# A change to a kernel

A Trainium2 kernel in raw Bass. Each change is traced through the code before it is run; then its result is given, and at the end why.

## The inputs

From the reference program:

~~~python
D_MODEL = 1024
BATCH = 1
SEQ = 256
DEPTH = 2
GRID_W = 64
CTX_LEN = 256
ROPE_THETA = 10000.0
NORM_EPS = 1e-6
SUBLN_EPS = 1e-5
LN_EPS = 1e-5
Q_BLOCK = 128
A_GROUPS = 8
A_WIDTH = D_MODEL // 2
A_GROUP_DIM = A_WIDTH // A_GROUPS
A_CHUNK = 128
B_HEADS = 4
B_HEAD_DIM = 64
B_V_DIM = 2 * B_HEAD_DIM
B_WIDTH = B_HEADS * B_V_DIM
B_QK = B_HEADS * 2 * B_HEAD_DIM
EVEN_IN = 3 * A_WIDTH + 2 * B_QK + 2 * B_WIDTH
EVEN_MIX = A_WIDTH + B_WIDTH
EVEN_SPLITS = (A_WIDTH, 2 * A_WIDTH, 3 * A_WIDTH, 3 * A_WIDTH + B_QK,
               3 * A_WIDTH + 2 * B_QK, 3 * A_WIDTH + 2 * B_QK + B_WIDTH)
C_HEADS = 8
C_NOPE = 128
C_ROPE = 64
C_V = 128
C_Q_RANK = 256
C_KV_RANK = 128
C_WIDTH = C_HEADS * C_V
ODD_IN = C_Q_RANK + C_KV_RANK + C_ROPE + C_WIDTH
ODD_SPLITS = (C_Q_RANK, C_Q_RANK + C_KV_RANK, C_Q_RANK + C_KV_RANK + C_ROPE)
N_EVEN = (DEPTH + 1) // 2
N_ODD = DEPTH // 2
F32 = jnp.float32
GLA_HEADS = 4
GLA_VW = D_MODEL // 2
GLA_DV = GLA_VW // GLA_HEADS
GLA_LORA = 16
def setup_inputs(seed=0):
    out = dict(first_inputs(seed))
    for name, value in second_inputs(seed + 1).items():
        if name != "x":
            out[name + "_2"] = value
    return out
def setup_inputs(seed=0):
    import zlib
    import numpy as np
    out = dict(_drawn_inputs(seed))
    spreads = {}
    factors = {'norm_w': 4.775,
     'ada_b': 3.534,
     'a_bs': 7.172,
     'a_ln_w': 7.886,
     'a_ln_b': 8.0,
     'b_lq1': 4.838,
     'b_lk1': 2.781,
     'b_lq2': 200.0,
     'b_lk2': 4.395,
     'b_subln_w': 6.906,
     'c_q_norm_w': 8.0,
     'c_kv_norm_w': 8.0,
     'gla_a_b_2': 4.827,
     'gla_norm_g_2': 4.761,
     'rwkv_w2_2': 8.0,
     'rwkv_a0_2': 3.099,
     'rwkv_k_k_2': 3.323,
     'rwkv_lnx_g_2': 2.803,
     'rwkv_lnx_b_2': 4.949}
    for name, (base, spread) in spreads.items():
        noise = np.random.default_rng([zlib.crc32(name.encode()), seed]).standard_normal(out[name].shape)
        drawn = base * np.exp(spread * noise) if base else spread * noise
        out[name] = __import__('jax').numpy.asarray(drawn.astype(out[name].dtype))
    for name, factor in factors.items():
        out[name] = (out[name] * factor).astype(out[name].dtype)
    return out
~~~

## The kernel

This version passes the check below. Parts that the changes do not touch are left out, as marked.

~~~python
import math
from contextlib import ExitStack, contextmanager
import numpy as np
import concourse.bass as bass
from concourse import mybir
F32 = mybir.dt.float32
F32R = mybir.dt.float32r
BF16 = mybir.dt.bfloat16
U32 = mybir.dt.uint32
ALU = mybir.AluOpType
ACT = mybir.ActivationFunctionType
AX_X = mybir.AxisListType.X
# ... lines 13 to 17 left out
SLOT = 2048
SLOTS = 4
WB = SLOT // KC
# ... lines 21 to 26 left out
C_H, C_N, C_R, C_V, C_Q, C_KV = 8, 128, 64, 128, 256, 128
# ... lines 28 to 49 left out
def constants():
# ... lines 51 to 64 left out
    parts["cosA"], parts["sinA"] = tiles(c), tiles(s)
# ... lines 66 to 123 left out
class Core:
    def __init__(self, nc, ctx, dram):
# ... lines 126 to 133 left out
        self.drained = {"act": self.sem("act_drained"), "dve": self.sem("dve_drained")}
# ... lines 135 to 197 left out
class Fills:
# ... lines 199 to 210 left out
    def wait_free(self, pe, n):
        if n >= BANKS:
            owner, count = self.count[n - BANKS]
            pe.wait_ge(self.k.drained[owner], count)
    def wait_drained(self, eng, n):
        owner, count = self.count[n]
        eng.wait_ge(self.k.drained[owner], count)
# ... lines 218 to 222 left out
    def drain(self, n, ins):
        ins.then_inc(self.k.drained[self.owners[n]], 1)
# ... lines 225 to 276 left out
def project(k, x, tokens, widths, outs, store, owner, low_on="pool", norm=None, loads=(), beside=None):
# ... lines 278 to 280 left out
    with nc.Block() as block:
        k.begin()
        split = Split(k, widths)
        counts, seen = [], dict(k.ndrained)
        for b in range(n):
            for i in range(len(outs(b))):
                seen[owner(b, i)] += 1
            counts.append(dict(seen))
        k.ndrained.update(seen)
        if beside:
            beside.begin(counts, loaded, 16 * len(loads))
        @block.tensor
        def _(pe):
            if norm:
                norm.tensor(pe)
            for b in range(n):
                if b >= 2:
                    for name in ("act", "dve"):
                        pe.wait_ge(k.drained[name], counts[b - 2][name])
# ... lines 300 to 321 left out
        def program(name, eng):
# ... lines 323 to 325 left out
            for b in range(-1, n):
# ... lines 327 to 333 left out
                if b >= 0 and name != "pool":
                    for i in range(len(outs(b))):
                        if owner(b, i) == name:
                            split.wait_done(eng, PARTS * b + PARTS - 1)
                            store(name, eng, b, i, k.bank[4 * (b % 2) + i]).then_inc(k.drained[name], 1)
# ... lines 339 to 360 left out
def plan_columns(k, w, c0, c1):
    for c in range(c0, c1, WB):
        n = min(WB, c1 - c)
        k.plan.append((w.rearrange("(k p) n -> p k n", p=P)[:, :, c:c + n], KC * n))
def setup(k):
# ... lines 366 to 370 left out
    with nc.Block() as block:
# ... lines 372 to 378 left out
        def _(act):
            o = CONST_AT["ident"][0]
            act.dma_start(k.ident[:, :], d["const"][:, o:o + P]).then_inc(loaded, 16)
            o = CONST_AT["ones"][0]
            act.dma_start(k.ones[:, :], d["const"][:, o:o + P]).then_inc(loaded, 16)
# ... lines 384 to 386 left out
def modulation(k, rms):
    nc = k.nc
    n = 24
    with k.room():
        cond = k.sb("silu_cond", [P, KC, 2])
        parts = k.sb("cond_parts", [P, KC, 4], F32R)
        rowed = k.sb("mod_rows", [4, n, WB])
        ready, turned = k.sem("cond_ready"), k.sem("mod_turned")
        with nc.Block() as block:
            k.begin()
            split = Split(k, [WB] * n)
# ... lines 398 to 409 left out
            def _(pe):
                pe.wait_ge(ready, 2)
                for b in range(n):
                    if 2 <= b < KC + 2:
                        rms.sum(pe, b - 2)
                    if b >= MOD_BANKS:
                        pe.wait_ge(k.drained["dve"], k.ndrained["dve"] + b - MOD_BANKS + 1)
                    for part in range(PARTS):
                        hi, lo = split.parts(pe, PARTS * b + part)
                        for c in range(KC // PARTS):
                            cc = KC // PARTS * part + c
                            pe.matmul(k.bank[b % MOD_BANKS][0:4, 0:WB], parts[:, cc, :], hi[:, c, :], start=(cc == 0), stop=False,
                                      skip_group_check=True)
                            mm = pe.matmul(k.bank[b % MOD_BANKS][0:2, 0:WB], parts[:, cc, 0:2], lo[:, c, :], start=False,
                                           stop=(cc == KC - 1), skip_group_check=True)
                        split.done(mm)
                for layer in range(2):
                    pe.wait_ge(k.drained["dve"], k.ndrained["dve"] + 12 * (layer + 1))
# ... lines 428 to 432 left out
            def _(dve):
# ... lines 434 to 436 left out
                for b in range(n + 1):
# ... lines 438 to 440 left out
                    if b >= 1:
# ... lines 442 to 444 left out
                        dve.tensor_copy(rowed[:, b - 1, :], k.bank[(b - 1) % MOD_BANKS][0:4, 0:WB]).then_inc(k.drained["dve"], 1)
# ... lines 446 to 536 left out
def project_out(k, src, tokens, update, name):
    per = 2 if tokens == T else 1
    outs = [("feature", [(0, P), (P, 2 * P)])] if per == 2 else [("feature", [(0, P)]), ("feature", [(P, 2 * P)])]
    project(k, src, tokens, [WB] * (D // WB), lambda b: outs,
# ... lines 541 to 587 left out
def rope_axial(eng, k, x, cos, sin, heads, tmp, S=None):
    S = S or k.pool
    xv = x.rearrange("p (h s e d) -> p (h s) e d", h=heads, s=2, e=2)
    tv = tmp.rearrange("p (h s e d) -> p (h s) e d", h=heads, s=2, e=2)
    x4 = x.rearrange("p (h s e d) -> p h s e d", h=heads, s=2, e=2)
    t4 = tmp.rearrange("p (h s e d) -> p h s e d", h=heads, s=2, e=2)
# ... lines 594 to 598 left out
    x3, t3 = x.rearrange("p (h d) -> p h d", h=heads), tmp.rearrange("p (h d) -> p h d", h=heads)
# ... lines 600 to 602 left out
def even_project(k, xn, proj, norm, beside, loads):
    kinds = ["gelu"] * 4 + ["silu"] * 2 + ["copy"] * 6 + ["silu"] * 2
    def store(name, eng, b, i, bank):
        func = {"gelu": ACT.Gelu, "silu": ACT.Silu, "copy": ACT.Copy}[kinds[b]]
        return copy(name, eng, proj[:, i, b * WB:b * WB + WB], bank[:, 0:WB], func)
    project(k, xn, TC, [WB] * 14, lambda b: [("token", m) for m in range(TC // P)], store,
            lambda b, i: "dve" if kinds[b] == "copy" else "act", norm=norm, beside=beside, loads=loads)
SPATIAL_AT = 7
class SpatialGating:
    def __init__(self, k, proj, wsT, row, const, mix, lam, rms):
        self.rms = rms
        self.k, self.proj, self.wsT, self.row, self.const, self.mix, self.lam = k, proj, wsT, row, const, mix, lam
        self.tmp = mix[:, 0, A_W:2 * A_W]
# ... lines 616 to 622 left out
    def begin(self, counts, loaded, n_loaded):
        self.counts, self.loaded, self.n_loaded = counts, loaded, n_loaded
    def half(self, m, s):
        return self.k.bank[4 * ((SPATIAL_AT + m) % 2) + s][:, WB:2 * WB].rearrange("p (g d) -> p g d", g=4)
# ... lines 627 to 643 left out
    def gpsimd(self, pool, b):
# ... lines 645 to 649 left out
        pool.wait_ge(k.drained["dve"], self.counts[9]["dve"])
        cos, sin = self.const("axcos")[:, m * B_D:m * B_D + B_D], self.const("axsin")[:, m * B_D:m * B_D + B_D]
        rope_axial(pool, k, self.proj[:, m, c0:c0 + 512], cos, sin, 2 * B_H, self.tmp)
        k.pool.settle(pool)
    def norm(self, dve, m):
        S, x = self.k.dve, self.vn[:, m % 2, :]
# ... lines 656 to 663 left out
        S, out = self.k.dve, self.mix[:, m, 0:A_W]
# ... lines 665 to 676 left out
    def vector(self, dve, b):
        k, S = self.k, self.k.dve
        if b == 4:
# ... lines 680 to 684 left out
            dve.wait_ge(k.drained["act"], self.counts[3]["act"])
# ... lines 686 to 697 left out
        if m == -1:
            self.norm(dve, 1)
            dve.wait_ge(k.drained["act"], self.counts[5]["act"])
# ... lines 701 to 928 left out
def odd_project(k, xn, cq, ckv, zT, norm):
# ... lines 930 to 938 left out
    project(k, xn, T, [WB, C_KV + C_R] + [WB] * 4, outs, store, lambda b, i: "dve" if b < 2 else "act", norm=norm)
def latent_norms(k, cq, ckv, row, const):
    nc = k.nc
    tmp = k.sb("odd_tmp", [P, C_Q])
    ss = k.sb("odd_ss", [P, 6])
    pooltmp = k.sb("krope_tmp", [P, C_R])
    with nc.Block() as block:
        k.begin()
        @block.gpsimd
        def _(pool):
            for m in range(4):
                kr = ckv[:, m, C_KV:C_KV + C_R]
                if m < 2:
                    rope_axial(pool, k, kr, const("axcos")[:, m * 64:m * 64 + 64], const("axsin")[:, m * 64:m * 64 + 64],
# ... lines 953 to 956 left out
        def _(dve):
            S = k.dve
            jobs = [(cq[:, m, :], "q_norm") for m in range(2)] + [(ckv[:, m, 0:C_KV], "kv_norm") for m in range(4)]
            for n, (x, w) in enumerate(jobs):
                width = x.shape[1]
                s = ss[:, n:n + 1]
                S.step(dve.tensor_tensor(tmp[:, 0:width], x, x, ALU.mult))
                S.settle(dve)
                S.step(dve.tensor_reduce(s, tmp[:, 0:width], AX_X, ALU.add))
# ... lines 966 to 1041 left out
def rotate_queries(k, qr, const):
    nc = k.nc
    tmp = k.sb("qrope_tmp", [P, 2, C_H * C_R])
    with nc.Block() as block:
        k.begin()
        def rotate(eng, S, m):
            rope_axial(eng, k, qr[:, m, :], const("axcos")[:, m * 64:m * 64 + 64], const("axsin")[:, m * 64:m * 64 + 64],
                       C_H, tmp[:, m, :], S)
# ... lines 1050 to 1071 left out
def first_block(k):
# ... lines 1073 to 1084 left out
    with k.room():
# ... lines 1086 to 1089 left out
        const = lambda name: consts[:, 0:128] if name == "axcos" else consts[:, 128:256]
        o = CONST_AT["axcos"][0]
        loads = [(rows[:, :], d["rows"].partition_broadcast(P)), (consts[:, :], d["const"][:, o:o + 256]), (wsT[:, :, :], d["a_wsT"])]
        nlam = k.sb("nlam", [P, 1])
        k.mod = k.sb("mod", [P, 2, 24, 2])
        with k.room():
# ... lines 1096 to 1098 left out
            with k.room():
                proj = k.sb("proj", [P, 4, 7 * A_W])
                with k.room():
                    xn = k.sb("xn_hi", [P, KC, TC], F32R), k.sb("xn_lo", [P, KC, TC], F32R)
                    rms.out = xn
                    even_project(k, xn, proj, rms, SpatialGating(k, proj, wsT, row, const, mix, nlam[:, :], rms), loads)
# ... lines 1105 to 1118 left out
        with k.room():
# ... lines 1120 to 1125 left out
            with k.room():
                latent_norms(k, cq, ckv, row, const)
# ... lines 1128 to 1138 left out
            with k.room():
                rotate_queries(k, qr, const)
# ... lines 1141 to 1201 left out
        k, S = self.k, self.k.dve
# ... lines 1203 to 1223 left out
def recurrent_project(k, b, loads):
# ... lines 1225 to 1234 left out
    def store(kind, eng, blk, i, bank):
        if blk < 2:
            return copy(kind, eng, b[("gq", "gk")[blk]], bank[:, :].rearrange("p (a t) -> p a t", a=2))
        if blk < 6:
            name = "gv" if blk < 4 else "gg"
            return copy(kind, eng, b[name][:, i, (blk % 2) * WB:(blk % 2) * WB + WB], bank[:, 0:WB], ACT.Silu if blk >= 4 else ACT.Copy)
# ... lines 1241 to 1247 left out
def recurrent_prepare(k, b, const):
# ... lines 1249 to 1267 left out
    with nc.Block() as block:
# ... lines 1269 to 1333 left out
        def _(dve):
# ... lines 1335 to 1357 left out
            for f in range(2):
                ins = dve.tensor_tensor_scan(b["gla"][:, f, :], const("within"), b["gla"][:, f, :], 0.0, ALU.mult, ALU.add)
# ... lines 1360 to 1375 left out
            for f in range(4):
                ins = dve.tensor_tensor_scan(b["cum"][:, f, :], const("within"), b["la"][:, f, :], 0.0, ALU.mult, ALU.add)
# ... lines 1378 to 1609 left out
                S.step(dve.tensor_tensor(b["S"][:, :, :], b["S"][:, :, :], spread(b["gdec"][:, :, last], 2, P), ALU.mult))
                S.settle(dve)
                dve.wait_ge(s3, 2 * c + 1)
                dve.tensor_tensor(b["S"][:, :, :], b["S"][:, :, :], k.bank[5][:, 0:2 * P].rearrange("p (f e) -> p f e", f=2),
                                  ALU.add).then_inc(s3_out, 1)
# ... lines 1615 to 1691 left out
def recurrent_layer(k):
    d = k.d
    c = lambda name: d["const"][:, CONST_AT[name][0]:CONST_AT[name][0] + CONST_AT[name][1]]
# ... lines 1695 to 1700 left out
    with k.room():
# ... lines 1702 to 1706 left out
        const = lambda name: cpart[:, P + 2:P + 2 + T]
# ... lines 1708 to 1712 left out
        with k.room():
# ... lines 1714 to 1722 left out
            with k.room():
# ... lines 1724 to 1741 left out
                with k.room():
                    recurrent_prepare(k, b, const)
# ... lines 1744 to 1763 left out
            load(k, "rows2", [(rows, d["rows"][n0:n1].partition_broadcast(P))])
            with k.room():
                recurrent_finish(k, b, row, mix)
        mixT = k.sb("mixT2_hi", [P, KC, T], F32R), k.sb("mixT2_lo", [P, KC, T], F32R)
        jobs = [([mix[:, m, 512 * g + P * f:512 * g + P * f + P] for f in range(4)],
                 tuple(x[:, 4 * g:4 * g + 4, m * P:m * P + P] for x in mixT)) for g in range(2) for m in range(2)]
        to_feature_major(k, jobs, "recurrent_mix", True)
        project_out(k, mixT, T, to_residual(k), "recurrent")
DSA_BLOCKS = [I_D + I_H] + [WB] * 2 + [2 * S_D] + [WB] * 4
def sparse_project(k, b, norm, loads, beside):
    def store(name, eng, blk, m, bank):
        if blk == 0:
            dst = b["kw"][:, m, 0:I_D + I_H]
        elif blk < 3:
            dst = b["qi"][:, m, (blk - 1) * WB:(blk - 1) * WB + WB]
        elif blk == 3:
            dst = b["kv"][:, m, :]
        else:
            dst = b["q"][:, m, (blk - 4) * WB:(blk - 4) * WB + WB]
        return copy(name, eng, dst, bank[:, 0:DSA_BLOCKS[blk]])
    project(k, (k.xh, k.xl), T, DSA_BLOCKS, lambda blk: [("token", 0), ("token", 1)], store,
            lambda blk, m: "dve" if blk < 4 else "act", norm=norm, loads=loads, beside=beside)
def rotate_halves(eng, S, x, heads, cos, sin, tmp, done):
    half = cos.shape[1]
    x3 = x.rearrange("p (g e) -> p g e", e=half)
    t3 = tmp[:, 0:heads * 2 * half].rearrange("p (g e) -> p g e", e=half)
    x4 = x.rearrange("p (h s e) -> p h s e", s=2, e=half)
    t4 = tmp[:, 0:heads * 2 * half].rearrange("p (h s e) -> p h s e", s=2, e=half)
    S.step(eng.tensor_tensor(t3, x3, spread(sin, 1, 2 * heads), ALU.mult))
    S.settle(eng)
    S.step(eng.tensor_tensor(x3, x3, spread(cos, 1, 2 * heads), ALU.mult))
    S.settle(eng)
    eng.tensor_tensor(x4[:, :, 0, :], x4[:, :, 0, :], t4[:, :, 1, :], ALU.subtract).then_inc(done, 1)
    eng.tensor_tensor(x4[:, :, 1, :], x4[:, :, 1, :], t4[:, :, 0, :], ALU.add).then_inc(done, 1)
class KeySelection:
    def __init__(self, k, b, const, norm, work):
        self.k, self.b, self.const, self.norm = k, b, const, norm
        flat = work.rearrange("p c t -> p (c t)")
        self.relu = flat[:, 0:8 * T].rearrange("p (n m t) -> p n m t", n=4, m=2)
        self.tmp, self.tmp_pool = work[:, KC, :], work[:, KC + 1, :]
        self.best = k.sb("best8", [P, 2, 8])
        self.rotated, self.turned, self.turned_out, self.scored, self.rectified, self.used, self.q_pool, self.q_dve, self.q_turned = (
            k.sem(n) for n in ("index_rotated", "index_turned", "index_turned_out", "index_scored", "rectified", "relu_used",
                               "q_rotated_pool", "q_rotated_dve", "q_turned"))
    def begin(self, counts, loaded, n_loaded):
        self.counts, self.loaded, self.n_loaded = counts, loaded, n_loaded
    def bank(self, n):
        return self.k.bank[(2, 6, 3, 7)[n % 4]]
    def turn(self, pe, bank, tiles):
        for i, x in enumerate(tiles):
            mm = pe.transpose(bank[:, i * P:i * P + P], x, self.k.ident[:, :])
        mm.then_inc(self.turned, 1)
    def score(self, pe, h):
        b = self.b
        r = slice(64 * (h % 2), 64 * (h % 2) + 64)
        for m in range(2):
            mm = pe.matmul(self.bank(h)[:, m * T:m * T + T], b["qiT"][r, h // 2, m * P:m * P + P], b["ki2T"][r, :], start=True, stop=True)
        mm.then_inc(self.scored, 1)
    def tensor(self, pe, blk):
        b = self.b
        qi = lambda f: [b["qi"][:, m, P * (f + i):P * (f + i) + P] for i in range(2) for m in range(2)]
        if blk == 3:
            pe.wait_ge(self.rotated, 8)
            self.turn(pe, self.bank(0), qi(0))
            self.turn(pe, self.bank(1), [b["ki2"][:, m, :] for m in range(2)])
        if blk == 4:
            pe.wait_ge(self.rotated, 16)
            self.turn(pe, self.bank(2), qi(2))
            self.turn(pe, self.bank(3), [b["kv"][:, m, 0:S_D] for m in range(2)])
            pe.wait_ge(self.turned_out, 2)
            self.score(pe, 0)
            self.score(pe, 1)
            pe.wait_ge(self.turned_out, 3)
            self.score(pe, 2)
            pe.wait_ge(self.turned_out, 4)
            self.score(pe, 3)
        if blk == 5:
            for h in range(4, I_H):
                pe.wait_ge(self.rectified, h - 3)
                self.score(pe, h)
        if blk == 8:
            for j in range(4):
                pe.wait_ge(self.rectified, 5 + j)
                pe.wait_ge(*((self.q_pool, 4 * j + 4) if j < 3 else (self.q_dve, 8)))
                for i in range(4):
                    f, m = 2 * j + i // 2, i % 2
                    mm = pe.transpose(self.bank(j)[:, i * P:i * P + P], b["q"][:, m, f * P:f * P + P], self.k.ident[:, :])
                mm.then_inc(self.q_turned, 1)
    def turn_out(self, act, n, dst, cols):
        act.wait_ge(self.turned, n + 1)
        src = self.bank(n)[:, 0:cols]
        if len(dst.shape) == 3:
            src = src.rearrange("p (f t) -> p f t", f=dst.shape[1])
        act.activation(dst, src, ACT.Copy).then_inc(self.turned_out, 1)
    def rectify(self, act, h):
        act.wait_ge(self.scored, h + 1)
        if h >= 4:
            act.wait_ge(self.used, 2 * (h - 3))
        act.activation(self.relu[:, h % 4, :, :], self.bank(h)[:, :].rearrange("p (m t) -> p m t", m=2), ACT.Relu).then_inc(self.rectified, 1)
    def scalar(self, act, blk):
        b = self.b
        if blk == 2:
            self.turn_out(act, 0, b["qiT"][:, 0:2, :], 2 * T)
            self.turn_out(act, 1, b["ki2T"][:, :], T)
        if blk == 3:
            self.turn_out(act, 2, b["qiT"][:, 2:4, :], 2 * T)
            self.turn_out(act, 3, b["kT"][:, :], T)
            act.wait_ge(self.norm.ready, KC)
            for h in range(4):
                self.rectify(act, h)
        if blk == 4:
            for h in range(4, I_H):
                self.rectify(act, h)
        if blk == 7:
            for j in range(4):
# ... lines 1879 to 1890 stand in the diff
                    pool.wait_ge(self.q_pool, 4 * j + 2 * m)
                rotate_halves(pool, self.k.pool, b["q"][:, m, j * WB:j * WB + WB], 2, const("cosA", m), const("sinA", m), self.tmp_pool, self.q_pool)
    def accumulate(self, dve, h):
        score = self.b["score"]
        for m in range(2):
            n = 2 * h + m
            dve.wait_ge(self.rectified, h + 1)
            r, w = self.relu[:, h % 4, m, :], self.b["wi"][:, m, h:h + 1]
            if h == 0:
                dve.tensor_scalar(score[:, m, :], r, w, None, ALU.mult).then_inc(self.used, 1)
            else:
                dve.wait_ge(self.used, n - 1)
                dve.scalar_tensor_tensor(out=score[:, m, :], in0=r, scalar=w, in1=score[:, m, :],
                                         op0=ALU.mult, op1=ALU.add).then_inc(self.used, 1)
    def choose(self, dve):
        S, const, best = self.k.dve, self.const, self.best
        score, bias = self.b["score"], self.b["bias"]
        dve.wait_ge(self.used, 2 * I_H)
        S.step(dve.tensor_tensor(score[:, :, :], score[:, :, :], const("causal"), ALU.mult))
        S.settle(dve)
        S.step(dve.tensor_tensor(score[:, :, :], score[:, :, :], const("notcausal"), ALU.add))
        S.settle(dve)
        for _ in range(TOPK // 8):
            for m in range(2):
                S.step(dve.max(best[:, m, :], score[:, m, 0:P * (m + 1)]))
            S.settle(dve)
            for m in range(2):
                x = score[:, m, 0:P * (m + 1)]
                S.step(dve.match_replace(x, best[:, m, :], x, GONE))
            S.settle(dve)
        S.step(dve.tensor_scalar(bias[:, :, :], score[:, :, :], 10 * NEG, None, ALU.is_lt))
        S.settle(dve)
        S.step(dve.tensor_tensor(bias[:, :, :], bias[:, :, :], const("causal"), ALU.mult))
        S.settle(dve)
        S.step(dve.tensor_scalar(bias[:, :, :], bias[:, :, :], -1.0, -NEG, ALU.add, ALU.mult))
    def vector(self, dve, blk):
        k, b, const, S = self.k, self.b, self.const, self.k.dve
        if blk < 4:
            dve.wait_ge(k.drained["dve"], self.counts[blk]["dve"])
        if blk == 0:
            dve.wait_ge(self.loaded, self.n_loaded)
            for m in range(2):
                x = b["kw"][:, m, 0:I_D]
                rotate_halves(dve, S, x, 1, const("cosI", m), const("sinI", m), self.tmp, self.q_dve)
                dve.wait_ge(self.q_dve, 2 * m + 2)
                for c in range(2):
                    dve.tensor_copy(b["ki2"][:, m, c * I_D:c * I_D + I_D], x).then_inc(self.rotated, 1)
                S.step(dve.tensor_scalar(b["wi"][:, m, :], b["kw"][:, m, I_D:I_D + I_H], I_H ** -0.5 * I_D ** -0.5, None, ALU.mult))
        if blk in (1, 2):
            for m in range(2):
                dve.wait_ge(self.rotated, 4 * blk + 2 * m)
                rotate_halves(dve, S, b["qi"][:, m, (blk - 1) * WB:(blk - 1) * WB + WB], 4, const("cosI", m), const("sinI", m), self.tmp, self.rotated)
        if blk == 3:
            for m in range(2):
                dve.wait_ge(self.rotated, 12 + 2 * m)
                rotate_halves(dve, S, b["kv"][:, m, 0:S_D], 1, const("cosA", m), const("sinA", m), self.tmp, self.rotated)
            S.settle(dve)
            for h in range(4):
                self.accumulate(dve, h)
        if blk == 4:
            for h in range(4, I_H):
# ... lines 1952 to 1961 stand in the diff
        b = {}
        mixT = k.sb("mixT3_hi", [P, S_H, T], F32R), k.sb("mixT3_lo", [P, S_H, T], F32R)
        with k.room():
            n0 = CONST_AT["cosA"][0]
            n1 = CONST_AT["notcausal"][0] + CONST_AT["notcausal"][1]
            cs = k.sb("consts3", [P, n1 - n0])
            def const(name, m=None):
                o, n = CONST_AT[name]
                if m is None:
                    return cs[:, o - n0:o - n0 + n].rearrange("p (m t) -> p m t", m=2)
                return cs[:, o - n0 + m * (n // 2):o - n0 + (m + 1) * (n // 2)]
            for name, shape in (("q", [P, 2, D]), ("kv", [P, 2, 2 * S_D]), ("qi", [P, 2, 512]), ("kw", [P, 2, I_D + I_H]),
                                ("ki2", [P, 2, 2 * I_D]), ("wi", [P, 2, I_H]), ("qT", [P, S_H, T]), ("kT", [P, T]),
                                ("qiT", [P, 4, T]), ("ki2T", [P, T]), ("score", [P, 2, T]), ("bias", [P, 2, T])):
                b[name] = k.sb("s_" + name, shape)
            with k.room():
                work = k.sb("ln_work", [P, KC + 2, T])
                norm = LayerNorm(k, ("ffn_g", 0), ("ffn_b", 0), "ffn0", work)
                sparse_project(k, b, norm, [(cs[:, :], d["const"][:, n0:n1])], KeySelection(k, b, const, norm, work))
            def scores_of(pe, unit, out):
                m, h = unit
                return pe.matmul(out, b["qT"][:, h, m * P:m * P + P], b["kT"][:, :], start=True, stop=True)
            def store(dve, u, bank):
                m, h = u
                t = slice(m * P, m * P + P)
                k.dve.step(dve.tensor_copy(mixT[0][:, h, t], bank))
                k.dve.settle(dve)
                return dve.tensor_tensor(mixT[1][:, h, t], bank, mixT[0][:, h, t].bitcast(F32), ALU.subtract)
            with k.room():
                attention(k, [(m, h) for m in range(2) for h in range(S_H)], T, scores_of,
                          lambda u, c: b["kv"][:, c, S_D:2 * S_D], S_D ** -0.5, lambda u: b["bias"][:, u[0], :], store, "sparse")
        project_out(k, mixT, T, to_residual(k), "sparse")
PAIR = 2
STREAM = P_N // PAIR
ROUND = SLOTS
ROUNDS = STREAM // ROUND // 2
STEPS = ROUND * PAIR
POOL_ROUNDS = 5
HALF_J = P_N // 2
GROUP = 4
SMALL = 21 * T
QUART = PART // P
def peer_source(k, layer, side, j):
    if side == "u":
        return k.d["peer_uT"][layer, bass.ds(j, PAIR)].rearrange("j p k i -> p j (k i)")
    return k.d["peer_v_2"][layer].rearrange("(i j) d -> i j d", j=P_N)[:, bass.ds(j, PAIR), :]
def peer_queries(k, qT, norm, loads):
    project(k, (k.xh, k.xl), T, [WB] * 4, lambda b: [("feature", [(0, P), (P, 2 * P)])],
            lambda name, eng, b, i, bank: copy(name, eng, qT[:, 2 * b:2 * b + 2, :], bank[:, :].rearrange("p (h t) -> p h t", h=2)),
            lambda b, i: "dve", norm=norm, loads=loads)
class Peer:
    def __init__(self, k, layer, hidden, qT, keys, iota):
        self.k, self.layer, self.hidden, self.qT, self.keys = k, layer, hidden, qT, keys
        self.o = HALF_J * T
        self.s = self.scratch(2 * 16 * P_N).rearrange("p (m i n) -> p m i n", m=2, i=16)
        self.v16 = self.scratch(512).rearrange("p (m i n) -> p m i n", m=2, i=16)
        self.i16 = self.scratch(512).bitcast(U32).rearrange("p (m i n) -> p m i n", m=2, i=16)
        self.i16f = self.scratch(512).rearrange("p (m i n) -> p m i n", m=2, i=16)
        self.cand = self.scratch(2 * P_H * 256).rearrange("p (m i n) -> p m i n", m=2, i=P_H)
        self.best = self.scratch(256).rearrange("p (m i n) -> p m i n", m=2, i=P_H)
        self.pos = self.scratch(256).bitcast(U32).rearrange("p (m i n) -> p m i n", m=2, i=P_H)
        self.half = self.scratch(512).bitcast(U32).rearrange("p (m s n) -> p m s n", m=2, s=2)
        self.halff = self.scratch(512).rearrange("p (m s n) -> p m s n", m=2, s=2)
        self.pick = self.scratch(P * 16).rearrange("p (i n) -> p i n", n=16)
        self.sums = self.scratch(16).rearrange("p (m n) -> p m n", m=2)
        self.row_of, self.col_of = (self.scratch(256).rearrange("p (m n) -> p m n", m=2) for _ in range(2))
        self.gate = self.scratch(256).rearrange("p (m i n) -> p m i n", m=2, i=P_H)
        self.rest = self.scratch(2 * T).rearrange("p (t c) -> p t c", c=2)
        self.iota = iota
        self.iota1 = k.sb("iota1", [P, P], BF16)
        at = 0
        def small(*shape):
            nonlocal at
            n = int(np.prod(shape))
            at += n
            return k.small[:, at - n:at]
        fold = lambda view, names, **sizes: view.rearrange("p (" + names + ") -> p " + names, **sizes)
        self.left = fold(small(2, GROUP, P), "g t i", g=2, t=GROUP)
        self.right = fold(small(2, GROUP, 3, HALF_J), "g t q j", g=2, t=GROUP, q=3)
        self.hot = fold(small(GROUP, HALF_J), "t j", t=GROUP)
# ... lines 2042 to 2210 left out
        k, S = self.k, self.k.dve
# ... lines 2212 to 2256 left out
        S, gate = self.k.dve, self.gate
# ... lines 2258 to 2264 left out
        k, S = self.k, self.k.dve
# ... lines 2266 to 2381 left out
def peer_layer(k, layer):
    nc, d = k.nc, k.d
    c = lambda name: d["const"][:, CONST_AT[name][0]:CONST_AT[name][0] + CONST_AT[name][1]]
# ... lines 2385 to 2484 left out
def lay_out(inputs):
# ... lines 2486 to 2508 left out
    a["const"], a["mask"] = CONST, MASK
# ... lines 2510 to 2520 left out
~~~

## The check

Each version is built for the chip and then run in the instruction-level simulator with its race detector on. The run must end, and the outputs must be finite and agree with the reference within bounds. A version can fail by a data race, a semaphore race, a deadlock, NaN or inf, wrong values, a read of memory that it has not written, or a refusal by the build. The simulator fills memory that was never written with NaN and refuses most reads of bytes that still belong to an earlier tile.

## Change 1, to the kernel above

~~~diff
--- before.py
+++ after.py
@@ -1879,12 +1879,12 @@
                 act.wait_ge(self.q_turned, j + 1)
                 self.k.act.step(act.activation(b["qT"][:, 2 * j:2 * j + 2, :], self.bank(j)[:, :].rearrange("p (f t) -> p f t", f=2), ACT.Copy))
     def gpsimd(self, pool, blk):
-        if blk not in (6, 7):
+        if blk != 6:
             return
         b, const = self.b, self.const
         pool.wait_ge(self.loaded, self.n_loaded)
         pool.wait_ge(self.norm.ready, KC)
-        for j in ((0, 1), (2,))[blk - 6]:
+        for j in range(2):
             pool.wait_ge(self.k.drained["act"], self.counts[4 + j]["act"])
             for m in range(2):
                 if j or m:
@@ -1952,10 +1952,10 @@
                 self.accumulate(dve, h)
             self.choose(dve)
         if blk == 7:
-            dve.wait_ge(k.drained["act"], self.counts[7]["act"])
-            for m in range(2):
-                dve.wait_ge(self.q_dve, 4 + 2 * m)
-                rotate_halves(dve, S, b["q"][:, m, 3 * WB:4 * WB], 2, const("cosA", m), const("sinA", m), self.tmp, self.q_dve)
+            for j, m in ((2, 0), (2, 1), (3, 0), (3, 1)):
+                dve.wait_ge(k.drained["act"], self.counts[4 + j]["act"])
+                dve.wait_ge(self.q_dve, 4 * j - 4 + 2 * m)
+                rotate_halves(dve, S, b["q"][:, m, j * WB:j * WB + WB], 2, const("cosA", m), const("sinA", m), self.tmp, self.q_dve)
 def sparse_layer(k):
     d = k.d
     with k.room():
~~~

### Trace

1. The diff, hunk by hunk.
 - `gpsimd`, guard: it becomes `if blk != 6`, so Pool's call at block 7 now returns at once.
 - `gpsimd`, loop: `((0, 1), (2,))[blk - 6]` becomes `range(2)`. This touches semaphore `q_pool`, buffer `b["q"]` columns 1024 to 1535, `tmp_pool`, and a wait on `drained["act"]`.
 - `vector`, block 7: one slice (j = 3) becomes two (j = 2, 3). This touches `q_dve`, `b["q"]` columns 1024 to 2047 if WB = 512 (with D = 1024 and four q blocks, WB is 256, so columns 512 to 1023), `self.tmp`, and waits on `counts[6]` and `counts[7]`.

2. Correction to the columns in step 1: `DSA_BLOCKS` ends in `[WB] * 4`, and `b["q"]` is `[P, 2, D]` with D = 1024, so WB = 256. Slice j covers columns 256j to 256j+255. Slice 2, columns 512 to 767, moves from Pool to DVE. `rotate_halves` is called with 2 heads, hence 256 columns at a half of 64; `tmp` is one row of `work`, T = 256 wide. The shapes fit. Both operands are SBUF fp32 and the operations are the ones DVE already ran on slice 3.

3. Are the slices written before they are rotated? The stores for q run in blocks 4 to 7, owned by "act". The new DVE loop waits `drained["act"] >= counts[4 + j]["act"]`: counts[6] for j = 2 and counts[7] for j = 3. Each is the count after that slice's block. This closes for both slices.

4. The DVE's own chain on `q_dve`. At block 0, two calls of `rotate_halves` each end in two `.then_inc(done, 1)`, so `q_dve` = 4. In block 7 the wait value is `4 * j - 4 + 2 * m`:
 - (2,0): wait 4, ends at 6.
 - (2,1): wait 6, ends at 8.
 - (3,0): wait 8, ends at 10.
 - (3,1): wait 10, ends at 12.
 Each wait equals the total so far, so the shared `self.tmp` is rewritten only after the preceding pair of readers has completed. The DVE does not block itself.

5. Pool's chain on `q_pool`. At block 6, (0,0) has no wait and ends at 2; (0,1) waits 2 and ends at 4; (1,0) waits 4 and ends at 6; (1,1) waits 6 and ends at 8. The drained waits are counts[4] and counts[5], both reachable. At block 7 the guard returns. The final value of `q_pool` is 8, where the earlier loop added slice 2 and reached 12.

6. Who consumes these semaphores? In `tensor`, `blk == 8`, which the diff leaves alone: `pe.wait_ge(*((self.q_pool, 4 * j + 4) if j < 3 else (self.q_dve, 8)))`.
 - j = 0: `rectified >= 5`, `q_pool >= 4`. Met.
 - j = 1: `rectified >= 6`, `q_pool >= 8`. Met by Pool's last increment.
 - j = 2: `rectified >= 7`, `q_pool >= 12`. The highest value is 8.
 - j = 3: `q_dve >= 8`.

7. Could anything else raise `q_pool` by 4? The name appears in `__init__`, in this wait, and in `gpsimd`, where it is passed as `done`. The DVE's new calls pass `self.q_dve`. No printed line increments `q_pool` from another engine, and it is created by its own `k.sem` call. The wait for 12 therefore has no producer left. The tensor queue stops there.

8. What follows the stop? `mm.then_inc(self.q_turned, 1)` runs for j = 0 and 1 only, so `q_turned` stays at 2. In `scalar`, block 7, ScalarE loops over four j with `act.wait_ge(self.q_turned, j + 1)`, and waits forever at 3. The Block cannot finish on either engine.

9. Does a race come earlier? At j = 3 the threshold `q_dve >= 8` would be too low: after the change 8 means only slice 2 is finished, and slice 3 finishes at 12, so transposes of columns 768 to 1023 would overlap the rotation. That access lies after the blocked wait in PE's stream, so it is never issued. The j = 0 and j = 1 transposes read columns Pool finished at 4 and 8. DVE's work on columns 512 to 1023 is disjoint from Pool's, and Pool uses `tmp_pool`, DVE `tmp`, separate rows of `work`.

10. Weighing: the starved wait `q_pool >= 12` is certain on every schedule and precedes the stale `q_dve >= 8` threshold, which is only latent behind it. The forecast is that the run hangs in the sparse projection, with PE at its j = 2 wait and ScalarE at `q_turned >= 3`.

Verdict before the run: it deadlocks (chance of passing: 2 in 100).

### Result

The version deadlocked.

~~~text
DeadlockException: Deadlock detected!
simulate(): machine quiescent with 15 timeline(s) still parked — deadlock:
  The program has branches, so an instruction said to be still to come may never run.
  Core 0: PE is stuck at I-15764 (Matmult, kernel.py:1850): q_rotated_pool (Sem213) is 8 and must be >= 12. Everything found on this core that adds to it has run; PL I-16336 (TensorTensor, kernel.py:1797) is the last in program order.
  Core 0: PL is stuck at I-16371 (EventSemaphore, just before kernel.py:256): barrier_Pool_Activation_PE_DVE_SP_gather (Sem96) is 2 and must be >= 4. SP I-16913 (Drain, just before kernel.py:177) would add 1, but comes 2 instructions after I-16369, where SP is stuck; 21 more instructions would add to it.
  Core 0: DVE is stuck at I-16367 (E
~~~

## Trying a fix

Step 6 found the fault: PE is stuck at `q_rotated_pool` 8 of 12, its j = 2 wait, because slice 2 now signals `q_dve`. Step 9's stale 8 for j = 3 belongs to the same line. PE needs the DVE totals 8 and 12 there. The printed message is cut.

~~~diff
--- before.py
+++ after.py
@@ -1845,5 +1845,5 @@
             for j in range(4):
                 pe.wait_ge(self.rectified, 5 + j)
-                pe.wait_ge(*((self.q_pool, 4 * j + 4) if j < 3 else (self.q_dve, 8)))
+                pe.wait_ge(*((self.q_pool, 4 * j + 4) if j < 2 else (self.q_dve, 4 * j)))
                 for i in range(4):
                     f, m = 2 * j + i // 2, i % 2
~~~

PE now waits for `q_pool` 4 and 8, then `q_dve` 8 and 12, which are the totals after each slice. The increments to 9 and beyond follow DVE's own wait for 8, so they are ordered after those PE counted. Reuse of `self.tmp` stays ordered: `choose` comes after the scores that needed `rotated` 16. The remaining risk lies in left-out parts of `project`, and it looks small. Chance of passing: 95 in 100.

The patched version passed the check.

The run confirms that both new thresholds can be reached and that the checked order holds; the patched version was not run on a chip. The patch cures the fault: PE waits for the engine that now rotates each slice, with no order beyond what the slices need. It keeps the whole change. The threshold for j = 3, mended in the same line, was not tested alone, and no other printed wait needs mending.

## Why change 1 failed

The deciding rule comes from the code and the run: a `wait_ge` needs enough increments of its own semaphore, whatever another engine signals on a different one. Before the change Pool's slice 2 supplied the last four on `q_pool`, and DVE rotated slice 3 alone, so 8 on `q_dve` covered it. A chip would hang as well, since the Trainium skill's page on debugging hangs lists an unsatisfiable semaphore wait as a usual cause; not run there.

The trace in hindsight. The forecast was right about the hang and PE's wait. Steps 6 and 7 decided it. The printed message is cut before any line on ScalarE, so its wait at `q_turned >= 3` rests on the code in step 8. Step 1 is false where it gives Pool's slice as "columns 1024 to 1535": slice 2 is columns 512 to 767, as step 2 then works out. Step 4's reason does not reach the first new call: the last readers of `self.tmp` before it are in block 3 and signal `rotated`, not `q_dve`. What orders that reuse is the chain from `rotated` 16 through the scores to the wait for `used` in `choose`. The second fault, in step 9, is sound by arithmetic, but no run shows it: PE stops first in the failing version, and the patched version mends both thresholds in one line. The result settles the doubt about a hidden producer of `q_pool`. `KC` is left out, so WB = 256 rests on `D` and the four q blocks.

To carry over. When a slice of work moves to another engine with its own semaphore, recount the total of both semaphores after each slice and check every consumer wait on either, including those in blocks the diff leaves alone, for both the name and the threshold.
